# A change to a kernel

A Trainium2 kernel in raw Bass. Each change is traced through the code before it is run; then its result is given, and at the end why.

## The inputs

From the reference program:

~~~python
D_MODEL = 1024
BATCH = 1
SEQ = 512
DEPTH = 1
MIX_WIDTH = D_MODEL
SB_WIDTH = D_MODEL // 2
SB_HEADS = 8
SB_HEAD_DIM = SB_WIDTH // SB_HEADS
POOL_WIDTH = MIX_WIDTH - SB_WIDTH
POOL_WINDOWS = (2, 4, 8, 16)
POOL_GROUPS = len(POOL_WINDOWS)
POOL_GROUP_DIM = POOL_WIDTH // POOL_GROUPS
IN_WIDTH = 3 * SB_WIDTH + POOL_WIDTH
D_FF = -(-8 * D_MODEL // (3 * 256)) * 256
Q_BLOCK = 128
N_MOD = 6
EPS = 1e-6
CHUNK = 64
SSD_EXPAND = 2
SSD_INNER = SSD_EXPAND * D_MODEL
SSD_HEAD_DIM = 64
SSD_HEADS = SSD_INNER // SSD_HEAD_DIM
SSD_GROUPS = 4
SSD_HPG = SSD_HEADS // SSD_GROUPS
SSD_STATE = 128
SSD_CONV = 4
SSD_XBC = SSD_INNER + 2 * SSD_GROUPS * SSD_STATE
SCONV_DIM = D_MODEL
SCONV_K = 3
FFN_HIDDEN = ((8 * D_MODEL + 767) // 768) * 256
IN_SIZES = (SSD_INNER, SSD_XBC, SSD_HEADS, SCONV_DIM, SCONV_DIM, SCONV_DIM, D_MODEL, D_MODEL)
IN_DIM = sum(IN_SIZES)
IN_SPLITS = tuple(int(v) for v in np.cumsum(IN_SIZES)[:-1])
_drawn_inputs = setup_inputs
def setup_inputs(seed=0):
    out = dict(first_inputs(seed))
    for name, value in second_inputs(seed + 1).items():
        if name != "x":
            out[name + "_2"] = value
    return out
def setup_inputs(seed=0):
    import zlib
    import numpy as np
    out = dict(_drawn_inputs(seed))
    spreads = {}
    factors = {'b_cond': 2.863, 'ssd_conv_b_2': 8.0, 'ssd_norm_w_2': 2.842, 'norm_ffn_w_2': 2.799}
    for name, (base, spread) in spreads.items():
        noise = np.random.default_rng([zlib.crc32(name.encode()), seed]).standard_normal(out[name].shape)
        drawn = base * np.exp(spread * noise) if base else spread * noise
        out[name] = __import__('jax').numpy.asarray(drawn.astype(out[name].dtype))
    for name, factor in factors.items():
        out[name] = (out[name] * factor).astype(out[name].dtype)
    return out
~~~

## The kernel

This version passes the check below. Parts that the changes do not touch are left out, as marked.

~~~python
from contextlib import ExitStack
import concourse.bass as bass
from concourse import mybir
F32 = mybir.dt.float32
F32R = mybir.dt.float32r
ALU = mybir.AluOpType
ACT = mybir.ActivationFunctionType
P = 128
T = 512
D = 1024
KT = D // P
FT = 2816 // P
NCH = T // P
EPS = 1e-6
RING = 4
R0 = 4
LEAD = 3
HEADS = 8
# ... lines 19 to 26 left out
QKVU = ["q0", "k0", "v0", "q1", "k1", "v1", "u0", "q2", "k2", "v2", "u1", "q3", "k3", "v3", "u2", "u3"]
EARLY = 4
BETWEEN = [("v1",), ("u0",), ("q2", "k2"), ("v2", "u1"), ("q3", "k3"), ("v3",), ("u2",), ("u3",)]
def nth(kind, p):
# ... lines 31 to 38 stand in the diff
U_GU2, U_DN2, U_END = 212, 256, 288
STEPS = 2 * KT
BESIDE = {0: ("sc", 2), 1: ("sc", 3), 2: ("sc", 4), 3: ("bc", 1), 4: ("sc", 5), 5: ("sc", 6), 6: ("sc", 7), 7: ("bc", 2),
          8: ("pj", 0), 9: ("pj", 1), 10: ("pj", 2), 11: ("bc", 3), 12: ("pj", 3), 13: ("pj", 4), 14: ("pj", 5), 15: ("pj", 6)}
PARTS_OF = {"sc": ("c", "x", "b"), "bc": ("B", "C"), "pj": ("gb", "pj")}
def beside(kind, m):
    return [(part, m) for part in PARTS_OF[kind]]
def mixer_units():
    order = beside("bc", 0) + beside("sc", 0) + beside("sc", 1)
# ... lines 48 to 65 left out
HL_WO = KT + JOINTS * (KT - len(POOL_L))
# ... lines 67 to 86 left out
C, NC = {}, 0
for _n, _k in _CONS:
    C[_n] = NC
    NC += _k
def hybrid_blocks(nc, w8, w22, wcond, wdt, wpool, vecs, cons, atts, sels, xin, out):
# ... lines 92 to 94 left out
    def sem(name):
        return ctx.enter_context(nc.semaphore(name))
    with ctx:
        con = sb("con", [P, NC])
# ... lines 99 to 104 left out
        acum_rows = nc.dram_tensor("acum_rows", (32, T), F32, kind="Internal").ap()
        raw = sb("raw", [P, RING, 1024])
        whi = sb("whi", [P, RING, 1024], F32R)
        wlo = sb("wlo", [P, RING, 1024], F32R)
# ... lines 109 to 116 left out
        gffn = sb("gffn", [P, KT])
        halves = sb("halves", [P, 32])
        def region(build):
            with ExitStack() as s:
                return build(lambda name, shape, dt=F32, stack=s: sb(name, shape, dt, stack))
        def phase_a(a):
# ... lines 123 to 127 left out
            t.update(h1l=a("h1l", [P, KT, T], F32R), mixh=a("mixh", [P, KT, T], F32R),
                     mixl=a("mixl", [P, KT, T], F32R), cond=a("cond", [P, RING, 1024]), macc=a("macc", [P, 2, 1024]),
# ... lines 130 to 133 left out
            t.update(qh=a("qh", [P, 2, T], F32R), kh=a("kh", [P, 2, T], F32R), vT=a("vT", [P, T]), vtok=a("vtok", [P, 2, NCH, P]),
                     pw=a("pw", [P, NZ]),
                     padA=a("padA", [P, 16 + T]), padB=a("padB", [P, 16 + T]), padC=a("padC", [P, 16 + T]),
                     pooled=a("pooled", [P, T]), wp=a("wp", [P, 4, P]))
# ... lines 138 to 153 left out
        mix2, h2h, h2l, fh1, fl1, hth, sqx, sg1, ff1, wdtr = region(phase_f)
# ... lines 155 to 166 left out
        def phase_e(a):
# ... lines 168 to 186 left out
                     cbm=a("cbm", [P, NCH, P]))
            t.update(btok=a("btok", [P, NCH, P]), atg=a("atg", [32, T]),
                     xr=a("xr", [P, 2, 3 + T]), cx=a("cx", [P, 2, T]), th=a("th", [P, T]), xs=a("xs", [P, 2, T]),
# ... lines 190 to 200 stand in the diff
        raw_in = [sem(f"raw_in{j}") for j in range(RING)]
        cond_in = [sem(f"cond_in{j}") for j in range(RING)]
        s_vec, s_con, s_att, s_wp, s_wdt, s_out, out_ready = map(
            sem, ("s_vec", "s_con", "s_att", "s_wp", "s_wdt", "s_out", "out_ready"))
        s_x = [sem(f"s_x{e}") for e in range(2)]
        s_keep, s_back, wd_zero, dtt_ready, dtr_done = map(sem, ("s_keep", "s_back", "wd_zero", "dtt_ready", "dtr_done"))
        hi_ready, lo_ready, unit_used, cond_used = map(sem, ("hi_ready", "lo_ready", "unit_used", "cond_used"))
# ... lines 208 to 214 stand in the diff
        ht_ready, hs_ready, hh_ready, hl_ready, hl_pool, upd_ready, res_ready = map(
            sem, ("ht_ready", "hs_ready", "hh_ready", "hl_ready", "hl_pool", "upd_ready", "res_ready"))
        qkvu_ready, vtr_done, vtok_ready = map(sem, ("qkvu_ready", "vtr_done", "vtok_ready"))
        qkl_ready = sem("qkl_ready")
        late_ready, z_done, az_ready, e_ready, l_ready, sp_ready, sph_ready, spl_ready = map(
            sem, ("late_ready", "z_done", "az_ready", "e_ready", "l_ready", "sp_ready", "sph_ready", "spl_ready"))
        mask_done, cum_done, w_ready, pv_done, mixh_ready, mixl_ready = map(
            sem, ("mask_done", "cum_done", "w_ready", "pv_done", "mixh_ready", "mixl_ready"))
        pad_zero, pstep, pooled_ready, pooly_done, poolh_ready, pooll_ready = map(
            sem, ("pad_zero", "pstep", "pooled_ready", "pooly_done", "poolh_ready", "pooll_ready"))
        gs_ready, us_ready = map(sem, ("gs_ready", "us_ready"))
        mix_ready, sg_ready, ff_ready, fh_ready, fl_ready = map(
            sem, ("mix_ready", "sg_ready", "ff_ready", "fh_ready", "fl_ready"))
        c_ready, pr_ready, cstep, cv_ready, vh_ready, vl_ready, sgb_ready, mrg_ready = map(
            sem, ("c_ready", "pr_ready", "cstep", "cv_ready", "vh_ready", "vl_ready", "sgb_ready", "mrg_ready"))
        xr_ready, tap, conv_ready, bc_ready, dt_done, dt_v, dt_a, acum_done, atok_ready = map(
            sem, ("xr_ready", "tap", "conv_ready", "bc_ready", "dt_done", "dt_v", "dt_a", "acum_done", "atok_ready"))
        cb_done, btr_done, rows_done, rows_ready, cbm_ready, btok_ready = map(
            sem, ("cb_done", "btr_done", "rows_done", "rows_ready", "cbm_ready", "btok_ready"))
# ... lines 234 to 245 left out
        def con_(name, lo=0, n=P, rows=P):
            return con[0:rows, C[name] + lo:C[name] + lo + n]
# ... lines 248 to 278 left out
        def _(sp):
# ... lines 280 to 308 left out
            sp.dma_start(con[:, :], cons[:, :]).then_inc(s_con, 16)
            def load_in(u):
                kind, p = QKVU[u]
                load_unit(u, u % RING, w8_at(4 * int(p) + "qkvu".index(kind)))
# ... lines 313 to 315 left out
                load_scale(0, i)
            load_in(0)
            load_in(1)
# ... lines 319 to 327 stand in the diff
            for u in range(RING, 2 * RING):
                load_in(u)
            for j in range(RING):
                load_cond(16 + j)
            for h in range(HEADS - 1):
# ... lines 333 to 342 left out
            sp.dma_start(wdtr[:, :, :], wdt[:, :, :]).then_inc(s_wdt, 16)
            down(U_DN1, 0)
            def load_rows(s):
# ... lines 346 to 348 left out
                rows = acum_rows[2 * s:2 * s + 2, :].unsqueeze(0).broadcast_to([P, 2, T])
# ... lines 350 to 411 left out
        def _(pe):
            def banks(taken, nb=4):
                n = len(taken)
                def wait(i, j):
                    it, pos = (i, j - nb) if j >= nb else (i - 1, j - nb + n)
                    s, base = taken[pos]
                    each = sum(r[0] is s for r in taken)
# ... lines 419 to 424 left out
            def unit(u, j, oh, ol, k0, n, bank, first=True, last=True, each=None, order=None, late=False):
                pe.wait_ge(hi_ready, u + 1)
                for i, k in enumerate(order or range(n - late)):
                    if each is not None:
                        pe.wait_ge(*each(k))
                    w = slice(k * P, (k + 1) * P)
                    pe.matmul(bank, whi[:, j, w], oh[:, k0 + k, :], start=first and i == 0, stop=False)
                    pe.matmul(bank, whi[:, j, w], ol[:, k0 + k, :], start=False, stop=False)
                pe.wait_ge(lo_ready, u + 1)
                for i, k in enumerate(order or range(n - late)):
                    mm = pe.matmul(bank, wlo[:, j, k * P:(k + 1) * P], oh[:, k0 + k, :], start=False,
                                   stop=last and i == n - 1)
                if late:
                    pe.wait_ge(*each(n - 1))
                    mm = strip(j, oh, ol, k0, n - 1, bank, slice(0, T), False, last)
                mm.then_inc(unit_used, 1)
# ... lines 441 to 462 left out
            def mod_sum(m):
                pe.wait_ge(cond_used, KT * m + KT)
                if m == 2:
                    pe.wait_ge(mod_ready, 3)
                for k in range(KT):
                    mm = pe.matmul(PR[:, 3, KT * m + k:KT * m + k + 1], macc[:, m % 2, k * P:(k + 1) * P],
                                   con_("ones", 0, 1), start=True, stop=True)
                mm.then_inc(msum_done, 1)
            def mod_part(m, ks, used):
                pe.wait_ge(cond_used, used)
                for k in ks:
                    mm = pe.matmul(PR[:, 3, KT * m + k:KT * m + k + 1], macc[:, m, k * P:(k + 1) * P], con_("ones", 0, 1),
                                   start=False, stop=True, skip_group_check=True)
                mm.then_inc(msum_done, 1)
            def early(u, part, other, k, start=False, stop=False):
                return pe.matmul(in_bank(u), part[:, u, k * P:(k + 1) * P], other[:, k, :], start=start, stop=stop)
            def early_pair(ks, between=None):
                for u in range(2):
                    pe.wait_ge(hi_ready, u + 1)
                    for k in ks:
                        if u == 0:
                            pe.wait_ge(*xa_high(k))
                        early(u, whi, mixh, k, start=k == 0)
                pe.wait_ge(lo_ready, 1)
                for k in ks:
                    early(0, wlo, mixh, k)
                for k in ks:
                    pe.wait_ge(xa_low, k + 1)
                    early(1, whi, mixl, k)
                    early(0, whi, mixl, k, stop=k == KT - 1)
                if between is not None:
                    between()
# ... lines 495 to 523 stand in the diff
            pe.wait_ge(s_con, 16)
# ... lines 525 to 535 stand in the diff
                elif u < EARLY + 3:
                    pe.wait_ge(qkl_ready, 2)
                else:
                    pe.wait_ge(qkvu_ready, u - 1)
                    if QKVU[u - 2][0] in "qk":
                        pe.wait_ge(qkl_ready, lows(u - 2))
                if u == EARLY:
                    first_whole(u)
                else:
                    unit(u, u % RING, h1h, h1l, 0, KT, in_bank(u))
            def first_whole(u):
# ... lines 547 to 553 stand in the diff
                for k in range(KT):
                    pe.matmul(in_bank(u), wlo[:, u % RING, k * P:(k + 1) * P], h1h[:, k, :], start=False, stop=False)
                for k in range(KT):
                    pe.wait_ge(hl_ready, k + 1)
                    mm = pe.matmul(in_bank(u), whi[:, u % RING, k * P:(k + 1) * P], h1l[:, k, :], start=False,
                                   stop=k == KT - 1)
                mm.then_inc(unit_used, 1)
            def v_turn(p):
                pe.wait_ge(qkvu_ready, EARLY if p == 0 else nth("v", p) + 1)
                if p >= 1:
                    pe.wait_ge(vtok_ready, p)
                if p >= 2:
                    pe.wait_ge(pooll_ready, p - 1)
# ... lines 567 to 605 left out
            def pool_map(g):
# ... lines 607 to 610 left out
                if g >= 2:
                    pe.wait_ge(pooll_ready, g)
                pe.matmul(PR[:, 2, :], wp[:, g, :], pooled[:, :], start=True, stop=True).then_inc(pooly_done, 1)
# ... lines 614 to 616 left out
            for h in range(HEADS):
# ... lines 618 to 627 left out
                    pool_map(h // 2 - 1)
                if h in (2, 4, 6):
                    mod_sum(1 + h // 2)
# ... lines 631 to 647 stand in the diff
                    pe.wait_ge(mix_ready, R0 + 4 * e + j + 1)
                    if e == 0:
                        pe.wait_ge(lo_ready, u + 1)
# ... lines 651 to 656 left out
                    mm.then_inc(half_done if e == 0 else unit_used, 1)
# ... lines 658 to 680 left out
            def gate_up(first, first_u, hh, hl, ready, gate_taken, up_taken):
                wait = banks([gate_taken, up_taken] * 2)
                with pe.Fori(first, FT // 2) as i:
                    for j in range(4):
                        wait(i, j)
                        unit(4 * i + (first_u + j), j, hh, hl, 0, KT, PR[:, j, :],
                             each=ready if j == 0 else None)
# ... lines 688 to 705 left out
            for e, c in enumerate(HALF):
                for j, (k0, nk) in enumerate(DOWN_K):
# ... lines 708 to 713 left out
                    if e == 1:
                        mm.then_inc(unit_used, 1)
# ... lines 716 to 719 left out
            def mixed(name, oh=None, ol=None, k0=0, each=None):
# ... lines 721 to 726 left out
                unit(u, u % RING, h3h if oh is None else oh, h3l if ol is None else ol, k0, KT, bank(name),
                     first=kind != "A1", last=kind != "A0", each=each)
            def first_units():
                pe.wait_ge(dt_v, 1)
# ... lines 731 to 739 stand in the diff
                            if e == 0 and k == 0:
                                pe.wait_ge(lo_ready, U_SC + j + 1)
                            mm = strip(j, h3h, h3l, 0, k, PR[:, j, :], c, k == 0, k == KT - 1)
                            if e == 1 and k == KT - 1:
                                mm.then_inc(unit_used, 1)
                    if e == 0:
                        x_sum(3)
                        pe.wait_ge(lo_ready, U_SC + 4)
                    for k in range(KT):
                        mm = strip(3, h3h, h3l, 0, k, PR[:, 3, :], c, k == 0, k == KT - 1)
# ... lines 750 to 758 stand in the diff
                for n, m in enumerate(("upto", "after", "ones")):
                    mm = pe.matmul(AX[:, 1, n * P:(n + 1) * P], con_(m), da[:, :, :].rearrange("p c h -> p (c h)"),
                                   start=True, stop=True)
                mm.then_inc(acum_done, 1)
                for c in range(NCH):
                    mm = pe.matmul(AX[0:32, 0, c * P:(c + 1) * P], da[:, c, :], con_("upto"), start=True, stop=True,
                                   skip_group_check=True)
# ... lines 766 to 870 left out
            for j in range(4):
                wait(0, j)
                unit(U_GU2 + j, j, h4h, h4l, 0, KT, PR[:, j, :],
                     each=(lambda k: (hl_ready, HL_WO + k + 1)) if j == 0 else None, late=j == 0)
# ... lines 875 to 906 left out
        def _(act):
            def hi(i, per, c):
                j = c % RING
                if not isinstance(i, int) or per * i + c >= RING:
                    act.wait_ge(unit_used, per * i + (c - RING + 1))
                act.wait_ge(raw_in[j], (per // RING * 16) * i + 16 * (c // RING + 1))
                act.activation(whi[:, j, :], raw[:, j, :], ACT.Copy).then_inc(hi_ready, 1)
# ... lines 914 to 934 left out
            def x_squares(q, ks):
                for k in ks:
                    if k == 0 and q >= 1:
                        act.wait_ge(sqx_done, q)
                    act.wait_ge(res_ready, KT * q + k + 1)
                    act.activation(sqx[:, k, :], x[:, k, HALF[q % 2]], ACT.Square).then_inc(sqx_ready, 1)
            def split_half(q, hh, ks, shift=None):
                for k in ks:
                    act.wait_ge(ht_ready, KT + KT * q + k + 1)
                    h, dst = hth[:, k % RING, :], hh[:, k, HALF[q % 2]]
                    if shift is None:
                        ins = act.activation(dst, h, ACT.Copy)
                    elif k in POOL_L:
                        act.activation(h, h, ACT.Identity, bias=shift(k)).then_inc(hs_ready, 1)
                        act.wait_ge(hs_ready, len(POOL_L) * q + POOL_L.index(k) + 1)
                        ins = act.activation(dst, h, ACT.Copy)
                    else:
                        ins = act.activation(dst, h, ACT.Identity, bias=shift(k))
                    ins.then_inc(hh_ready, 1)
            def h1_high(k):
                act.wait_ge(xa_full, k + 1)
                act.activation(h1h[:, k, :], xn[:, k, :], ACT.Identity, bias=mod[:, k:k + 1]).then_inc(h1_ready, 1)
# ... lines 957 to 969 left out
            hi(0, 4, 0)
            xa(2)
            hi(0, 4, 1)
# ... lines 973 to 991 stand in the diff
                if kind == 0:
                    if p >= 2:
                        act.wait_ge(z_done, 4 * p - 4)
                    ins = act.activation(qh[:, p % 2, :], PR[:, u % 2, :], ACT.Copy, scale=0.125)
# ... lines 996 to 1007 left out
                ins.then_inc(qkvu_ready, 1)
# ... lines 1009 to 1039 left out
            def pool_high(g):
                act.wait_ge(pooly_done, g + 1)
                act.activation(mixh[:, 4 + g, :], PR[:, 2, :], ACT.Copy, scale=vec_("pool_scale", g)).then_inc(
                    poolh_ready, 1)
            def pair_high(p):
                act.wait_ge(pv_done, 2 * p + 2)
                act.activation(mixh[:, p, :], AX[:, 3, :], ACT.Copy).then_inc(mixh_ready, 1)
            act.wait_ge(bias_ready, 2)
            act.activation(kh[:, 0, :], PR[:, 1, :], ACT.Identity, bias=bias[:, 1:2]).then_inc(qkvu_ready, 1)
# ... lines 1049 to 1054 stand in the diff
            act.activation(late[:, :, :], att[:, :, :], ACT.Copy).then_inc(late_ready, 1)
            hi(0, 4, 6)
            in_step(4)
            for h in range(HEADS):
# ... lines 1059 to 1076 left out
            def keep(slot, v, bank, dst, c):
                act.wait_ge(vacc, v)
                act.activation(sq[:, slot, 0:c.stop - c.start], bank[:, c], ACT.Square).then_inc(msq_ready, 1)
                act.activation(dst[:, c], bank[:, c], ACT.Copy).then_inc(mix_ready, 1)
            def out_piece(n):
                m, c = PIECES_OUT[n]
                act.wait_ge(*((half_done, n - 3) if 4 <= n < KT else (unit_used, U_OUT + m + 1)))
                keep(n % 2, V_OUT + max(n - 1, 0), PR[:, m % 4, :], mix1[:, m, :], c)
            def shift1(k):
# ... lines 1086 to 1090 left out
            for n in range(4, KT):
                out_piece(n)
            mix_rms(0)
            out_piece(8)
            hi(0, 4, U_GU1)
# ... lines 1096 to 1107 stand in the diff
            mix_rms(1)
            split_half(0, h2h, (4, 5, 6, 7), shift1)
            x_squares(1, range(KT))
            x_rms(1)
            split_half(1, h2h, range(KT), shift1)
            def feed_forward(n, first_u, sg, ff, fh):
                def pair(i, early=False):
                    for b in range(2):
                        hi(i, 4, first_u + 2 * b + LEAD + (early and b == 0))
                        if n == 1:
                            act.wait_ge(unit_used, 4 * i + (first_u + 2 * b + 1))
# ... lines 1119 to 1125 left out
                        act.activation(tile(fh, 2 * i + b), ff[:, b, :], ACT.Copy).then_inc(fh_ready, 1)
                if n == 1:
                    pair(0, early=True)
# ... lines 1129 to 1137 stand in the diff
                act.wait_ge(*((half_done, 5) if n == KT - 1 else (unit_used, U_DN1 + 4 * m + 4)))
                keep(n % 2, V_DN1 + n - 1, PR[:, (0, 1, 2)[n - 6], :], mix2[:, m, :], c)
            with act.Fori(0, KT // 2 - 1) as i:
                for b in range(2):
                    for j in range(4):
                        hi(i, 8, U_DN1 + 4 * b + j + LEAD)
                    act.wait_ge(unit_used, 8 * i + (U_DN1 + 4 * b + 4))
# ... lines 1145 to 1149 left out
            down_piece(7)
            mix_rms(2)
            hi(0, 4, U_SC)
            x_squares(2, (0, 1))
# ... lines 1154 to 1162 stand in the diff
            hi(0, 4, U_SC + 3)
            split_half(2, h3h, range(3, KT))
            x_squares(3, range(KT))
            x_rms(3)
            split_half(3, h3h, range(KT))
            def ahead(name):
                if AT[name] >= U_SC + 4:
                    hi(0, 4, AT[name] + LEAD)
                act.wait_ge(unit_used, AT[name] + 1)
            def taken(name):
# ... lines 1173 to 1176 left out
                act.activation(xr[:, n % 2, 3:], bank(name), ACT.Copy).then_inc(xr_ready, 1)
# ... lines 1178 to 1182 left out
            def part(name):
# ... lines 1184 to 1189 left out
                if kind == "c":
                    if m >= 2:
                        act.wait_ge(pr_ready, m - 1)
                    act.activation(cb[:, m % 2, :], bank(name), ACT.Copy).then_inc(c_ready, 1)
                elif kind == "b":
                    act.wait_ge(cv_ready, m + 1)
                    act.activation(vh[:, m, :], cv[:, m % 2, :], ACT.Copy).then_inc(vh_ready, 1)
                elif kind == "gb":
                    if m >= 2:
                        act.wait_ge(mrg_ready, m - 1)
                    act.activation(sgb[:, m % 2, :], bank(name), ACT.Sigmoid).then_inc(sgb_ready, 1)
            def v_square(s):
                act.wait_ge(yv_ready, s + 1)
                act.wait_ge(vacc, V_SSD - 1 + s)
# ... lines 1204 to 1210 stand in the diff
            hi(0, 4, U_SC + 5)
            part(("c", 0))
            hi(0, 4, U_SC + 6)
# ... lines 1214 to 1216 left out
            act.activation(ea[:, :], vec[:, V["a_log"]:V["a_log"] + 32], ACT.Exp).then_inc(dt_a, 1)
            act.preload_act_table_set("natural_log_exp_and_others")
            act.wait_ge(dt_v, 4)
            act.activation(dte[:, :, :], dte[:, :, :], ACT.Exp).then_inc(dt_a, 1)
            act.wait_ge(dt_a, 3)
            act.activation(dte[:, :, :], dte[:, :, :], ACT.Ln, bias=1.0).then_inc(dt_a, 1)
# ... lines 1223 to 1321 left out
        def _(dve):
# ... lines 1323 to 1325 left out
            def half_h(q, scale, shift, hh, hl, beside=lambda k: None):
# ... lines 1327 to 1348 left out
            def half_x(q, mix, gate, beside=lambda k: None):
                c = HALF[q % 2]
                dve.wait_ge(r_ready, 2 * q + 2)
                def residual(k):
                    dve.wait_ge(upd_ready, KT * q + k + 1)
                    dve.tensor_tensor(x[:, k, c], x[:, k, c], step_half(q, k), ALU.add).then_inc(res_ready, 1)
                for k in range(KT):
                    if k >= 2:
                        dve.wait_ge(res_ready, KT * q + k - 1)
                    dve.scalar_tensor_tensor(step_half(q, k), mix[:, k, c], gate[:, k:k + 1], r_half(q), ALU.mult,
                                             ALU.mult).then_inc(upd_ready, 1)
                    if k > 0:
                        residual(k - 1)
                    beside(k)
                residual(KT - 1)
            def mod_unit(at):
                j, (m, k) = at % RING, divmod(at, KT) if at >= 2 * KT else (0, at - KT)
                dve.wait_ge(cond_in[j], 16 * (at // RING + 1))
                if k == 0:
                    if m >= 2:
                        dve.wait_ge(msum_done, max(m, 3))
                    ins = dve.tensor_scalar(macc[:, m % 2, :], cond[:, j, :], cvec[:, k:k + 1], None, ALU.mult)
                else:
                    dve.wait_ge(cond_used, at)
                    ins = dve.scalar_tensor_tensor(macc[:, m % 2, :], cond[:, j, :], cvec[:, k:k + 1],
                                                   macc[:, m % 2, :], ALU.mult, ALU.add)
                ins.then_inc(cond_used, 1)
            def mod_scale(e, i):
# ... lines 1377 to 1381 left out
                for a in range(2):
                    part, k = cond[:, j, 512 * a:512 * a + 512], 2 * i + a
# ... lines 1384 to 1390 left out
            def scale(e):
                c = slice(4 * e, 4 * e + 4)
                dve.wait_ge(msum_done, e + 1)
                dve.scalar_tensor_tensor(amix[:, c], PR[:, 3, KT + 4 * e:KT + 4 * e + 4], 1.0, cols("g_mix_pre", 4 * e, 4),
                                         ALU.add, ALU.mult).then_inc(mod_ready, 1)
            def norm_x(k):
                dve.tensor_tensor(xn[:, k, :], x[:, k, :], AX[:, 1, :], ALU.mult).then_inc(ht_ready, 1)
# ... lines 1398 to 1404 left out
            def h1_lower(k):
                dve.wait_ge(h1_ready, k + 1)
                dve.scalar_tensor_tensor(h1l[:, k, :], xn[:, k, :], mod[:, k:k + 1], h1h[:, k, :], ALU.add,
                                         ALU.subtract).then_inc(hl_ready, 1)
# ... lines 1409 to 1422 left out
            xa(3)
            for k in range(4):
                xa_lower(k)
# ... lines 1426 to 1434 stand in the diff
                xa_lower(k)
            for n in range(1, KT):
                mod_unit(KT + n)
            dve.wait_ge(msum_done, 3)
            dve.tensor_scalar(mod[:, 0:KT], PR[:, 3, 0:KT], 1.0, None, ALU.mult).then_inc(mod_ready, 1)
# ... lines 1440 to 1467 stand in the diff
            def mask(h):
                for n, (_, _, blocks) in enumerate(PARTS):
                    dve.wait_ge(z_done, 2 * h + n + 1)
# ... lines 1471 to 1491 left out
            def pooling(g):
                dve.wait_ge(qkvu_ready, nth("u", g) + 1)
                src = padA
                for s in range(g + 1):
                    dst, w = (padB, padC)[s % 2], 1 << s
                    pool_step(dve.tensor_tensor(dst[:, 16:], src[:, 16:], src[:, 16 - w:16 - w + T], ALU.add))
                    dve.wait_ge(pstep, counts["pool"])
                    src = dst
                if g >= 1:
                    dve.wait_ge(pooly_done, g)
                pool_step(dve.scalar_tensor_tensor(pooled[:, :], src[:, 16:], 1.0 / (2 << g), padA[:, 16:], ALU.mult,
                                                   ALU.subtract))
                pool_step(dve.tensor_tensor(pfix[:, :], src[:, 16:32], con_("inv", 16 * g, 16), ALU.mult))
                dve.wait_ge(pstep, counts["pool"])
                dve.tensor_tensor(pooled[:, 0:16], pfix[:, :], padA[:, 16:32], ALU.subtract).then_inc(pooled_ready, 1)
# ... lines 1507 to 1510 left out
            def pair_low(p):
                dve.wait_ge(mixh_ready, p + 1)
                dve.tensor_tensor(mixl[:, p, :], AX[:, 3, :], mixh[:, p, :], ALU.subtract).then_inc(mixl_ready, 1)
            def qk_low(kind, p):
                u = nth(kind, p)
                dve.wait_ge(qkvu_ready, u + 1)
# ... lines 1517 to 1519 left out
                dve.scalar_tensor_tensor(dst[:, p % 2, :], in_bank(u), 0.125 if kind == "q" else 1.0, src[:, p % 2, :],
                                         ALU.mult, ALU.subtract).then_inc(qkl_ready, 1)
            for h in range(HEADS):
# ... lines 1523 to 1525 left out
                if h in (2, 4, 6):
                    pair_low(h // 2 - 1)
                if h == 7:
# ... lines 1529 to 1544 stand in the diff
                dve.wait_ge(msq_ready, per * i + (first + c + 1))
                dve.wait_ge(vacc, per * i + (v0 + c))
                dve.tensor_tensor(ssum[:, :], ssum[:, :], sq[:, slot, :], ALU.add).then_inc(vacc, 1)
# ... lines 1548 to 1552 left out
            def out_piece(n):
                add_piece(PIECES_OUT, n, 0, V_OUT)
# ... lines 1555 to 1561 left out
            dve.tensor_tensor(gffn[:, :], mod[:, 40:48], cols("g_ffn_post"), ALU.mult).then_inc(mod_ready, 1)
            for n in range(4, KT):
                out_piece(n)
# ... lines 1565 to 1572 stand in the diff
                done = FT * (n - 1)
                with dve.Fori(0, FT // 2) as i:
                    for b in range(2):
                        if n == 1:
                            dve.wait_ge(sg_ready, 2 * i + (R0 + done + b + 1))
                            dve.wait_ge(unit_used, 4 * i + (first_u + 2 * b + 2))
                            dve.tensor_tensor(ff[:, b, :], sg[:, b, :], PR[:, 2 * b + 1, :], ALU.mult).then_inc(ff_ready, 1)
                        else:
                            dve.wait_ge(unit_used, 4 * i + (first_u + 2 * b + 1))
# ... lines 1582 to 1584 left out
                            dve.wait_ge(unit_used, 4 * i + (first_u + 2 * b + 2))
# ... lines 1586 to 1588 left out
                            dve.tensor_tensor(ff[:, b, :], ff[:, b, :], sg[:, b, :], ALU.mult).then_inc(ff_ready, 1)
                        dve.wait_ge(fh_ready, 2 * i + (done + b + 1))
                        dve.tensor_tensor(tile(fl, 2 * i + b), ff[:, b, :], tile(fh, 2 * i + b), ALU.subtract).then_inc(
# ... lines 1592 to 1602 stand in the diff
            with dve.Fori(0, KT // 2 - 1) as i:
                for b in range(2):
                    accumulate(i, 2, b, b, N_OUT, V_DN1)
# ... lines 1606 to 1612 stand in the diff
            dve.memset(pr[:, :, 0:2], 0.0).then_inc(pad_zero, 1)
            dve.wait_ge(dt_done, 1)
            dve.memset(xr[:, :, 0:3], 0.0).then_inc(pad_zero, 1)
            dve.wait_ge(pad_zero, 5)
            def conv4(name):
# ... lines 1618 to 1621 left out
                if n >= 2 and CONVS[n - 2][0] != "xs":
                    dve.wait_ge(bc_ready, sum(c[0] != "xs" for c in CONVS[:n - 1]))
                dve.tensor_scalar(cx[:, n % 2, :], xr[:, n % 2, 0:T], vec_("conv_w", chan), vec_("conv_b", chan), ALU.mult,
                                  ALU.add).then_inc(tap, 1)
                for k in (1, 2, 3):
                    dve.wait_ge(tap, 3 * n + k)
                    dve.scalar_tensor_tensor(cx[:, n % 2, :], xr[:, n % 2, k:k + T], vec_("conv_w", chan + 24 * k),
                                             cx[:, n % 2, :], ALU.mult, ALU.add).then_inc(tap if k < 3 else conv_ready, 1)
            def part(name):
# ... lines 1631 to 1713 left out
                dve.scalar_tensor_tensor(xs[:, s % 2, :], th[:, :], 1.0, cx[:, CONVS.index(("xs", s)) % 2, :], ALU.add,
                                         ALU.mult).then_inc(xs_ready, 1)
# ... lines 1716 to 1811 left out
def kernel(**inputs):
# ... lines 1813 to 1822 left out
    z, xs, b_, c_ = (tiles(w2[:, s:s + n]) for s, n in ((0, 2048), (2048, 2048), (4096, 512), (4608, 512)))
# ... lines 1824 to 1868 left out
~~~

## The check

Each version is built for the chip and then run in the instruction-level simulator with its race detector on. The run must end, and the outputs must be finite and agree with the reference within bounds. A version can fail by a data race, a semaphore race, a deadlock, NaN or inf, wrong values, a read of memory that it has not written, or a refusal by the build. The simulator fills memory that was never written with NaN and refuses most reads of bytes that still belong to an earlier tile.

## Change 1, to the kernel above

~~~diff
--- before.py
+++ after.py
@@ -31,8 +31,8 @@
     return QKVU.index(f"{kind}{p}")
 def lows(u):
     return sum(name[0] in "qk" for name in QKVU[:u + 1])
-OUT_K = (0, 1, 2, 4, 5, 6, 7, 3)
-SUMS_OUT = {(1, 7): (0, 1), (2, 2): (2,), (2, 5): (3,), (2, 7): (4,), (3, 0): (5,), (3, 1): (6,), (3, 2): (7,)}
+OUT_K = (0, 1, 2, 4, 5, 6, 3, 7)
+SUMS_OUT = {(1, 7): (0, 1), (2, 2): (2,), (2, 4): (3,), (2, 5): (4,), (2, 6): (5,), (2, 7): (6,), (3, 0): (7,)}
 SUMS_GU1 = {6: (0,), 7: (1, 2)}
 U_IN, U_OUT, U_GU1, U_DN1 = 0, 16, 24, 68
 U_SC, U_WO = 100, 204
@@ -190,11 +190,11 @@
                      xdt=a("xdt", [P, NCH, P]), xde=a("xde", [P, 3, P]), seg=a("seg", [P, 2, NCH, P]),
                      st=a("st", [P, 3, P]))
             with ExitStack() as s:
-                t.update(wdth=a("wdth", [P, 32 * KT + 96], F32R, s), wdtl=a("wdtl", [P, 32 * KT + 96], F32R, s))
+                t.update(wdt2=a("wdt2", [P, 64 * KT + 64], F32R, s), twice=a("twice", [P, 32], F32, s))
             t.update(eab=a("eab", [P, T]), yb=a("yb", [P, T]), gz=a("gz", [P, T]), abc_b=a("abc_b", [P, 2, T]))
             return t.values()
         (x_re, h3h, h3l, yh, vh, vl, cb, pr, cv, yl, yy, mh, ml, sga, ta, sgb, dt, dte, da, dta, ea, atok, toend, dec, cbm,
-         btok, atg, xr, cx, th, xs, xdt, xde, seg, st, wdth, wdtl, eab, yb, gz, abc_b) = region(phase_e)
+         btok, atg, xr, cx, th, xs, xdt, xde, seg, st, wdt2, twice, eab, yb, gz, abc_b) = region(phase_e)
         PR = ctx.enter_context(nc.psum_tensor("PR", [P, 4, T], F32))
         AX = ctx.enter_context(nc.psum_tensor("AX", [P, 4, T], F32))
         AXf = AX[:, :, :].rearrange("p a b -> p (a b)")
@@ -208,7 +208,7 @@
         cvec_ready, mod_ready, msum_done, shift_ready, bias_ready, scale_step = map(
             sem, ("cvec_ready", "mod_ready", "msum_done", "shift_ready", "bias_ready", "scale_step"))
         xa_scalar, xa_vector, xa_low, xa_full, h1_ready = map(sem, ("xa_scalar", "xa_vector", "xa_low", "xa_full", "h1_ready"))
-        bias_rows, rows_taken, bias_done, q_whole = map(sem, ("bias_rows", "rows_taken", "bias_done", "q_whole"))
+        rows_taken, bias_done, q_whole = map(sem, ("rows_taken", "bias_done", "q_whole"))
         sq_ready, sq_used, ss_ready, ln_ready, r_ready = map(sem, ("sq_ready", "sq_used", "ss_ready", "ln_ready", "r_ready"))
         msq_ready, vacc = map(sem, ("msq_ready", "vacc"))
         half_done, sqx_ready, sqx_done = map(sem, ("half_done", "sqx_ready", "sqx_done"))
@@ -319,9 +319,8 @@
             for i in range(4):
                 load_scale(1, i)
             load_in(2)
+            load_in(3)
             for n in range(KT):
-                if n == 4:
-                    load_in(3)
                 load_cond(KT + n, n)
             sp.dma_start(att[:, :, :], atts[:, :, :]).then_inc(s_att, 16)
             sp.dma_start(wp[:, :, :], wpool[:, :, :]).then_inc(s_wp, 16)
@@ -495,29 +494,28 @@
                 pe.wait_ge(lo_ready, 2)
                 for k in ks:
                     early(1, wlo, mixh, k, stop=k == KT - 1)
-            def early_unit(u, between=None):
+            def early_unit(u, ks, between=None):
                 pe.wait_ge(hi_ready, u + 1)
-                for k in range(KT):
+                for k in ks:
                     early(u, whi, mixh, k, start=k == 0)
                     early(u, whi, mixl, k)
                 if between is not None:
                     between()
                 pe.wait_ge(lo_ready, u + 1)
+                for k in ks:
+                    early(u, wlo, mixh, k, stop=k == KT - 1)
+            def shift_rows(u):
+                pe.wait_ge(shift_ready, 2)
                 for k in range(KT):
-                    early(u, wlo, mixh, k, stop=k == KT - 1)
-            def shift_rows():
-                pe.wait_ge(shift_ready, 2)
-                for u in (0, 2):
-                    for k in range(KT):
-                        for part in (whi, wlo):
-                            mm = pe.matmul(AX[0:2, 3, u * P:(u + 2) * P], shifts[:, k, :], part[:, u:u + 2, k * P:(k + 1) * P],
-                                           start=k == 0 and part is whi, stop=k == KT - 1 and part is wlo,
-                                           skip_group_check=True)
-                    mm.then_inc(unit_used, 2)
-            def shift_columns():
-                pe.wait_ge(rows_taken, 1)
-                for u in range(EARLY):
-                    mm = pe.matmul(AX[:, 0, u:u + 1], pooled[0:2, u * P:(u + 1) * P], con_("ones", 0, 1, rows=2), start=True,
+                    for part in (whi, wlo):
+                        mm = pe.matmul(AX[0:2, 3 - u // 2 * 2, 0:2 * P], shifts[:, k, :], part[:, u:u + 2, k * P:(k + 1) * P],
+                                       start=k == 0 and part is whi, stop=k == KT - 1 and part is wlo,
+                                       skip_group_check=True)
+                mm.then_inc(unit_used, 2)
+            def shift_columns(u):
+                pe.wait_ge(rows_taken, u // 2 + 1)
+                for n in (u, u + 1):
+                    mm = pe.matmul(AX[:, 0, n:n + 1], pooled[0:2, n * P:(n + 1) * P], con_("ones", 0, 1, rows=2), start=True,
                                    stop=True, skip_group_check=True)
                 mm.then_inc(bias_done, 1)
             pe.wait_ge(s_vec, 16)
@@ -525,11 +523,15 @@
             pe.matmul(PR[:, 3, 0:16], con_("ident"), vec[:, V["b_cond"]:V["b_cond"] + 16], start=True, stop=True)
             sumsq(range(KT))
             mod_part(1, range(4), 4)
-            early_pair(range(4), between=lambda: mod_part(1, range(4, KT), 8))
+            early_pair(range(4))
+            early_unit(2, range(4))
+            early_unit(3, range(4), between=lambda: mod_part(1, range(4, KT), 8))
             early_pair(range(4, KT))
-            early_unit(2)
-            early_unit(3, between=lambda: mod_part(0, range(KT), 16))
-            shift_rows()
+            early_unit(2, range(4, KT))
+            early_unit(3, range(4, KT), between=lambda: mod_part(0, range(KT), 16))
+            shift_rows(0)
+            shift_rows(2)
+            shift_columns(0)
             def in_unit(u):
                 if u == EARLY:
                     pe.wait_ge(mod_ready, 3)
@@ -547,7 +549,7 @@
                 pe.wait_ge(hi_ready, u + 1)
                 for k in range(KT):
                     if k == 4:
-                        shift_columns()
+                        shift_columns(2)
                     pe.wait_ge(h1_ready, k + 1)
                     pe.matmul(in_bank(u), whi[:, u % RING, k * P:(k + 1) * P], h1h[:, k, :], start=k == 0, stop=False)
                 pe.wait_ge(lo_ready, u + 1)
@@ -631,17 +633,29 @@
                 values(h)
                 if h == 6:
                     pool_map(2)
-            mod_sum(5)
             pool_map(3)
-            for m in range(4):
-                if m == 0:
-                    pe.wait_ge(qkvu_ready, 16)
+            def out_first():
+                pe.wait_ge(qkvu_ready, 16)
+                pe.wait_ge(hi_ready, U_OUT + 1)
+                for i, k in enumerate(OUT_K):
+                    pe.wait_ge(*((mixl_ready, k + 1) if k < 4 else (pooll_ready, k - 3)))
+                    pe.matmul(PR[:, 0, :], whi[:, 0, k * P:(k + 1) * P], mixh[:, k, :], start=i == 0, stop=False)
+                    pe.matmul(PR[:, 0, :], whi[:, 0, k * P:(k + 1) * P], mixl[:, k, :], start=False, stop=False)
+                    if i == 5:
+                        pe.wait_ge(lo_ready, U_OUT + 1)
+                        for k2 in OUT_K[:6]:
+                            pe.matmul(PR[:, 0, :], wlo[:, 0, k2 * P:(k2 + 1) * P], mixh[:, k2, :], start=False, stop=False)
+                for i, k in enumerate(OUT_K[6:]):
+                    mm = pe.matmul(PR[:, 0, :], wlo[:, 0, k * P:(k + 1) * P], mixh[:, k, :], start=False, stop=i == 1)
+                mm.then_inc(unit_used, 1)
+            out_first()
+            for m in range(1, 4):
                 if m == 2:
+                    mod_sum(5)
                     pe.wait_ge(pooll_ready, 4)
                 if m == 3:
                     pe.wait_ge(mod_ready, 4)
-                unit(U_OUT + m, m, mixh, mixl, 0, KT, PR[:, m, :], order=OUT_K,
-                     each=(lambda k: (mixl_ready, k + 1) if k < 4 else (pooll_ready, k - 3)) if m == 0 else None)
+                unit(U_OUT + m, m, mixh, mixl, 0, KT, PR[:, m, :], order=OUT_K)
             for e, c in enumerate(HALF):
                 for j in range(4):
                     u = U_OUT + 4 + j
@@ -731,9 +745,9 @@
                 for e, c in enumerate(HALF):
                     for k in range(KT):
                         pe.wait_ge(*h_low(2 + e, k))
-                        for n, (hx, wx) in enumerate(((h3h, wdth), (h3l, wdth), (h3h, wdtl))):
-                            mm = pe.matmul(AX[:, 1, c], wx[:, 32 * k:32 * k + P], hx[:, k, c], start=k == 0 and n == 0,
-                                           stop=k == KT - 1 and n == 2)
+                        for n, hx in enumerate((h3h, h3l)):
+                            mm = pe.matmul(AX[:, 1, c], wdt2[:, 64 * k:64 * k + P], hx[:, k, c], start=k == 0 and n == 0,
+                                           stop=k == KT - 1 and n == 1)
                         if e == 1 and k == KT - 1:
                             mm.then_inc(dt_done, 1)
                         for j in range(3):
@@ -750,9 +764,10 @@
                 mm.then_inc(unit_used, 1)
             def dt_turn():
                 pe.wait_ge(dtt_ready, 1)
+                pe.wait_ge(wd_zero, 3)
                 for c in range(NCH):
-                    mm = pe.transpose(AX[:, 0, 32 * c:32 * c + 32], sgb[0:32, 0, c * P:(c + 1) * P],
-                                      con_("ident", 0, 32, rows=32))
+                    mm = pe.matmul(AX[:, 0, 32 * c:32 * c + 32], sgb[0:64, 0, c * P:(c + 1) * P], twice[0:64, :],
+                                   start=True, stop=True)
                 mm.then_inc(dtr_done, 1)
             def dt_running():
                 pe.wait_ge(dt_v, 6)
@@ -973,19 +988,19 @@
             for k in range(4):
                 xa_whole(k)
             hi(0, 4, 2)
+            hi(0, 4, 3)
             act.wait_ge(mod_ready, 2)
             for k in range(4, KT):
                 xa(k)
             for k in range(4, KT):
                 xa_whole(k)
-            hi(0, 4, 3)
             act.wait_ge(mod_ready, 3)
             act.activation(shifts[:, :, 0], mod[:, 0:KT], ACT.Copy).then_inc(shift_ready, 1)
-            for k in range(3):
+            for k in range(6):
                 h1_high(k)
             hi(0, 4, 4)
-            for k in range(3, KT):
-                h1_high(k)
+            h1_high(6)
+            h1_high(7)
             def in_result(u):
                 p, kind = int(QKVU[u][1]), "qkvu".index(QKVU[u][0])
                 act.wait_ge(unit_used, u + 1)
@@ -1049,6 +1064,7 @@
             for p in range(2):
                 act.wait_ge(q_whole, p + 1)
                 act.activation(qh[:, p, :], pw[:, p * T:(p + 1) * T], ACT.Copy).then_inc(qkvu_ready, 1)
+            act.wait_ge(bias_ready, 4)
             act.activation(vT[:, :], PR[:, 2, :], ACT.Identity, bias=bias[:, 2:3]).then_inc(qkvu_ready, 1)
             hi(0, 4, 5)
             act.wait_ge(s_att, 16)
@@ -1096,12 +1112,12 @@
             x_squares(0, (0, 1, 2))
             out_piece(9)
             hi(0, 4, U_GU1 + 1)
-            x_squares(0, (3, 4, 5))
-            out_piece(10)
-            x_squares(0, (6, 7))
+            x_squares(0, range(3, KT))
             hi(0, 4, U_GU1 + 2)
             x_rms(0)
-            split_half(0, h2h, (0, 1), shift1)
+            split_half(0, h2h, (0,), shift1)
+            out_piece(10)
+            split_half(0, h2h, (1,), shift1)
             out_piece(11)
             split_half(0, h2h, (2, 3), shift1)
             hi(0, 4, U_GU1 + 3)
@@ -1129,9 +1145,10 @@
                 with act.Fori(1 if n == 1 else 0, FT // 2) as i:
                     pair(i)
             feed_forward(1, U_GU1, sg1, ff1, fh1)
-            act.wait_ge(wd_zero, 2)
+            act.wait_ge(wd_zero, 1)
             act.wait_ge(s_wdt, 16)
-            act.activation(wdth[:, 0:32 * KT], wdtr[:, :, :].rearrange("p a b -> p (a b)"), ACT.Copy).then_inc(dt_a, 1)
+            wdt_high = wdt2[:, 0:64 * KT].rearrange("p (k n) -> p k n", k=KT)[:, :, 0:32]
+            act.activation(wdt_high, wdtr[:, :, :], ACT.Copy).then_inc(dt_a, 1)
             act.preload_act_table_set("natural_log_exp_and_others")
             def down_piece(n):
                 m, c = PIECES_DN[n]
@@ -1154,9 +1171,8 @@
             hi(0, 4, U_SC + 1)
             x_squares(2, (2, 3, 4))
             hi(0, 4, U_SC + 2)
-            x_squares(2, (5,))
+            x_squares(2, (5, 6, 7))
             down_piece(8)
-            x_squares(2, (6, 7))
             x_rms(2)
             mix_rms(3)
             split_half(2, h3h, (0, 1, 2))
@@ -1204,7 +1220,7 @@
                 act.activation(sq[:, s % 2, :], yy[:, s, :], ACT.Square).then_inc(vsq_ready, 1)
             act.wait_ge(pad_zero, 5)
             act.wait_ge(dt_done, 1)
-            act.activation(sgb[0:32, 0, :], AX[0:32, 1, :], ACT.Copy).then_inc(dtt_ready, 1)
+            act.activation(sgb[0:64, 0, :], AX[0:64, 1, :], ACT.Copy).then_inc(dtt_ready, 1)
             taken(("B", 0))
             hi(0, 4, U_SC + 4)
             taken(("C", 0))
@@ -1426,9 +1442,10 @@
             for i in range(4):
                 mod_scale(1, i)
             dve.wait_ge(s_x[1], 16)
-            for k in range(4, KT):
+            norm_x(4)
+            scale(1)
+            for k in range(5, KT):
                 norm_x(k)
-            scale(1)
             dve.wait_ge(mod_ready, 2)
             mod_unit(KT)
             for k in range(4, KT):
@@ -1440,28 +1457,37 @@
             dve.wait_ge(shift_ready, 1)
             dve.wait_ge(mod_ready, 3)
             dve.tensor_tensor(shifts[:, :, 1], mod[:, 0:KT], shifts[:, :, 0], ALU.subtract).then_inc(shift_ready, 1)
-            for k in range(3):
-                h1_lower(k)
-            dve.wait_ge(unit_used, EARLY)
-            dve.tensor_copy(pooled[0:2, :], AX[0:2, 3, :]).then_inc(rows_taken, 1)
-            for k in range(3, 6):
-                h1_lower(k)
-            dve.wait_ge(bias_done, 1)
-            dve.tensor_copy(bias[:, 0:EARLY], AX[:, 0, 0:EARLY]).then_inc(bias_ready, 1)
-            dve.tensor_scalar(bias[:, 4:6], AX[:, 0, 0:EARLY:3], 0.125, None, ALU.mult).then_inc(bias_ready, 1)
-            dve.wait_ge(bias_ready, 2)
+            def rows(u):
+                dve.wait_ge(unit_used, u + 2)
+                dve.tensor_copy(pooled[0:2, u * P:(u + 2) * P], AX[0:2, 3 - u // 2 * 2, 0:2 * P]).then_inc(rows_taken, 1)
+            def columns(u):
+                q = 4 + u // 2
+                dve.wait_ge(bias_done, u // 2 + 1)
+                dve.tensor_copy(bias[:, u:u + 2], AX[:, 0, u:u + 2]).then_inc(bias_ready, 1)
+                dve.tensor_scalar(bias[:, q:q + 1], AX[:, 0, 3 * (u // 2):3 * (u // 2) + 1], 0.125, None, ALU.mult).then_inc(
+                    bias_ready, 1)
+                dve.wait_ge(bias_ready, u + 2)
             def whole_q(p):
                 dve.tensor_scalar(pw[:, p * T:(p + 1) * T], in_bank(3 * p), 0.125, bias[:, 4 + p:5 + p], ALU.mult,
                                   ALU.add).then_inc(q_whole, 1)
             def whole_q_low(p):
                 dve.wait_ge(qkvu_ready, p + 2)
                 dve.tensor_tensor(ql[:, p, :], pw[:, p * T:(p + 1) * T], qh[:, p, :], ALU.subtract).then_inc(qkl_ready, 1)
+            for k in range(3):
+                h1_lower(k)
+            rows(0)
+            h1_lower(3)
+            h1_lower(4)
+            rows(2)
+            h1_lower(5)
+            columns(0)
             whole_q(0)
             h1_lower(6)
             h1_lower(7)
             dve.wait_ge(qkvu_ready, 1)
             dve.scalar_tensor_tensor(kl[:, 0, :], PR[:, 1, :], bias[:, 1:2], kh[:, 0, :], ALU.add,
                                      ALU.subtract).then_inc(qkl_ready, 1)
+            columns(2)
             whole_q(1)
             whole_q_low(0)
             whole_q_low(1)
@@ -1529,16 +1555,22 @@
                     pool_low(2)
                 if h in (2, 4):
                     pooling(h // 2 - 1)
+                if h == HEADS - 1:
+                    break
                 for n in range(16 + 4 * h, 20 + 4 * h):
                     if n == 18 + 4 * h and h in (2, 4):
                         qk_low("q", h // 2 + 1)
                     mod_unit(n)
                 if h in (0, 2, 4):
                     qk_low("k", h // 2 + 1)
-                if h in (6, 7):
-                    pooling(h - 4)
+                if h == 6:
+                    pooling(2)
+            pooling(3)
+            mod_unit(44)
             pair_low(3)
             pool_low(3)
+            for n in range(45, 48):
+                mod_unit(n)
             dve.wait_ge(msum_done, 7)
             dve.tensor_tensor(mod[:, 16:48], PR[:, 3, 16:48], cols("b_cond", 16, 32), ALU.add).then_inc(mod_ready, 1)
             def accumulate(i, per, c, slot, first, v0):
@@ -1565,8 +1597,7 @@
             dve.wait_ge(mod_ready, 7)
             h_1 = (lambda k: affn[:, k:k + 1], lambda k: mod[:, 24 + k:25 + k], h2h, h2l)
             half_x(0, mix1, gmix, lambda k: out_piece({2: 8, 4: 9}[k]) if k in (2, 4) else None)
-            out_piece(10)
-            half_h(0, *h_1, lambda k: out_piece(11) if k == 1 else None)
+            half_h(0, *h_1, lambda k: out_piece(10 + k) if k < 2 else None)
             half_x(1, mix1, gmix)
             half_h(1, *h_1)
             def feed_forward(n, first_u, sg, ff, fh, fl):
@@ -1592,11 +1623,13 @@
                             fl_ready, 1)
             feed_forward(1, U_GU1, sg1, ff1, fh1, fl1)
             dve.wait_ge(unit_used, U_DN1)
-            dve.memset(wdth[:, 32 * KT:].bitcast(F32), 0.0).then_inc(wd_zero, 1)
-            dve.memset(wdtl[:, 32 * KT:].bitcast(F32), 0.0).then_inc(wd_zero, 1)
+            dve.memset(wdt2[:, 64 * KT:].bitcast(F32), 0.0).then_inc(wd_zero, 1)
+            for e in range(2):
+                dve.tensor_copy(twice[32 * e:32 * e + 32, :], con[32 * e:32 * e + 32, C["ident"] + 32 * e:C["ident"] + 32 * e + 32]
+                                ).then_inc(wd_zero, 1)
             dve.wait_ge(dt_a, 1)
-            dve.tensor_tensor(wdtl[:, 0:32 * KT], wdtr[:, :, :].rearrange("p a b -> p (a b)"), wdth[:, 0:32 * KT],
-                              ALU.subtract).then_inc(dt_v, 1)
+            wdt_parts = wdt2[:, 0:64 * KT].rearrange("p (k n) -> p k n", k=KT)
+            dve.tensor_tensor(wdt_parts[:, :, 32:64], wdtr[:, :, :], wdt_parts[:, :, 0:32], ALU.subtract).then_inc(dt_v, 1)
             def down_piece(n):
                 add_piece(PIECES_DN, n, N_OUT, V_DN1)
             dve.memset(ssum[:, :], 0.0).then_inc(vacc, 1)
@@ -1606,7 +1639,8 @@
             down_piece(6)
             down_piece(7)
             h_2 = (lambda k: cols("norm_mix_w_2", k, 1), None, h3h, h3l)
-            half_x(2, mix2, gffn, lambda k: down_piece(8) if k == 6 else None)
+            half_x(2, mix2, gffn)
+            down_piece(8)
             half_h(2, *h_2)
             half_x(3, mix2, gffn)
             half_h(3, *h_2)
~~~

### Trace

1. Hunks in order.
 - `OUT_K`, `SUMS_OUT`: order of k in the out projection and places of the x sums.
 - `wdt2` [P,576], `twice` [P,32] replace `wdth`/`wdtl` (2×352 columns); `bias_rows` goes.
 - SP: `load_in(3)` moves before the cond loads.
 - PE: `early_unit` takes `ks`; `shift_rows(u)` writes AX bank 3 or 1; `shift_columns(u)` writes AX bank 0, columns u and u+1; both are called in two turns.
 - PE: `out_first`; `mod_sum(5)` moves behind unit m=1.
 - PE: dt matmul with `wdt2`; `dt_turn` becomes a matmul with `twice`.
 - ACT: `hi(0,4,3)`, `h1_high`, out and down pieces move; `bias_ready` 4 before `vT`; `wdt_high`; `sgb[0:64]`.
 - DVE: `scale(1)` moves; `rows`, `columns` split; mod units 44 to 47 and the pieces move; `twice` is filled.

2. Space: 576+32=608 columns against 704 before, so the stack shrinks. At k=7 the slice `64*7:64*7+128` ends at 576, the tile's end. The memset fills 512:576, ACT fills columns 0:32 of each 64, DVE fills 32:64. Every column read has a writer.

3. Is the dt arithmetic intact? AX rows 0:32 collect (h3h+h3l)·high and rows 32:64 collect (h3h+h3l)·low. `twice` stacks two 32×32 identities, taken from `con` on matching partitions, so the matmul over 64 rows adds both and transposes. `pe.wait_ge(wd_zero, 3)` covers one memset and two copies, and ACT's `wd_zero` 1 covers the memset. Values hold.

4. Early units: four slots for u=0..3, no reuse. ACT issues hi for 0, 1, 2, 3, 4 in that order, so `hi_ready` u+1 still names unit u. Each group gets `start` at k=0 and `stop` at k=7. Units 2 and 3 on k 0..3 run after `early_pair(range(4))`, which has waited `xa_low` through 4, so `mixh`/`mixl` are there.

5. `shift_rows`: u=0 writes `AX[0:2, 3, 0:256]`, u=2 writes `AX[0:2, 1, 0:256]`. `unit_used` goes to 2, then 4; `rows(0)` waits 2 and `rows(2)` waits 4. While DVE reads bank 3, PE writes bank 1, so these two are apart by bank. Does bank 1 still serve `norm_x`? PE waits `shift_ready` 2, whose increment sits on DVE behind `norm_x(7)`, and VectorE is strict FIFO. That closes bank 1.

6. `shift_columns(0)` waits `rows_taken` 1, writes columns 0,1 of AX bank 0 and raises `bias_done` to 1. DVE's `columns(0)` waits `bias_done` 1 and then reads `AX[:, 0, 0:2]` and `AX[:, 0, 0:1]`. `shift_columns(2)` runs in `first_whole` at k=4: it waits `rows_taken` 2 and writes `AX[:, 0, 2:3]` and `AX[:, 0, 3:4]`. This is the same bank 0, all 128 partitions.

7. Question: is that write behind the reads of `columns(0)`? DVE order is `rows(0)`, `h1_lower(3)`, `h1_lower(4)`, `rows(2)`, `h1_lower(5)`, `columns(0)`. `rows_taken` reaches 2 at `rows(2)`, two places before `columns(0)`, so that wait gives no order.
 Other waits on PE's way: `in_unit(4)` has `mod_ready` 3, raised before the shifts. `hi_ready` 5 comes from ACT's `hi(0, 4, 4)`, after `h1_high(5)`. `h1_ready` 1 to 4 come from ACT. Among ACT's preceding instructions (`h1_high` 0..5, hi 4) nothing waits on `bias_ready`; that wait comes later, before `kh`. So no chain leads from `columns(0)` to PE.

8. The columns differ (0:2 against 2:4), so no byte is shared. The Trainium skill's PSUM page says a TensorE write and a VectorE access in one bank and quadrant at once collide even at disjoint columns, and that guarding must be by bank. Before the change, all four columns were written before one `bias_done`, and only then read. Now a PE write and two DVE reads of AX bank 0 are unordered. ACT's 1024-wide `hi` probably puts PE later in time than the short DVE reads, but no semaphore enforces it.

9. `columns(2)`: waits `bias_done` 2, writes bias 2:4 and 5:6 from column 3; `bias_ready` reaches 4, and `vT` waits 4. `kh` waits 2, which `columns(0)` supplies. Counts fit.

10. `out_first`: `qkvu_ready` 16 frees PR 0. The order 0,1,2,4,5,6,3,7 waits `mixl_ready` 4 and then `pooll_ready` 4; DVE runs `pair_low(3)` and then `pool_low(3)`. The wlo pass covers the first six, then 3 and 7, with one stop. `mod_sum(5)` needs `cond_used` 48: mod units 16..43 come in h 0..6, then 44, then 45..47 with no wait on PE's later work. No cycle. PR 3 is rewritten only after `mod_ready` 4.

11. x sums: `hi(0,4,U_GU1+2)` waits `unit_used` 23 (j=2 done), and sums 3..6 in j=2 need squares that ACT issues earlier. `hi(U_GU1+1)` waits 22, reached before j=2. That closes the cycle here. `out_piece(10)` follows `split_half` for k=0 on ACT and rides beside k=0 on DVE; the body of `half_h` is left out, so the exact place there cannot be judged.

12. Weighing: the rest lines up in counts, shapes and values. One new pair is unordered on the printed lines: PE `shift_columns(2)` against DVE `columns(0)` in AX bank 0. The forecast is a data race of the PSUM bank kind; the doubt is whether the detector goes by order or by actual overlap, and by bank or by bytes.

Verdict before the run: it fails with a data race (chance of passing: 36 in 100).

### Result

The version failed with a data race.

~~~text
PsumBankConflict: PSUM bank conflict (core 0): PE WRITE(AX) and the earlier DVE READ(AX) both use PSUM bank 4, partitions 0-31, and nothing orders them: the earlier instruction is DVE instruction #59 and engine PE is only synchronized with DVE instructions through #56.
Prior Instruction I-9420 : DVE TensorScalarPtr out=[dt.float32@bias_set+4:[[8, 128], [1, 1]]] in=[dt.float32@AX_set:[[2048, 128], [1, 1]], 0.125] op0=AluOpType.mult reverse0=False op1=AluOpType.bypass reverse1=False apply_transpose=False is_tensor_scalar_addr=False is_scalar_tensor_tensor=False is_tensor_tensor_scan=False negate_second_output=False  update:S[bias_ready]++1
Current Instruction I-1053 :  PE Matmult wait:S[rows_taken]>=2 out=[dt.float32@AX_set+2:[[2048, 128], [1, 1]]] in=[dt.float32@con_set:[[576, 2], [1, 1]], dt.float32@pooled_set+256:[[512, 2], [1, 128]]] start_tensor_calc=True stop_tensor_calc=True tile_size=(32, 128) tile_position=(0, 0) 
~~~

## Trying a fix

Steps 6 to 8 found this: the PE write with `wait:S[rows_taken]>=2` at `AX_set+2` is `shift_columns(2)`, and the earlier DVE read, updating `bias_ready`, is the `tensor_scalar` in `columns(0)`. PE needs `bias_ready` 2 before writing bank 0 again, since `rows_taken` 2 comes earlier.

~~~diff
--- before.py
+++ after.py
@@ -550,4 +550,5 @@
                 for k in range(KT):
                     if k == 4:
+                        pe.wait_ge(bias_ready, 2)
                         shift_columns(2)
                     pe.wait_ge(h1_ready, k + 1)
~~~

`bias_ready` 2 is raised by the second AX read of `columns(0)`, so both reads precede the PE write. `columns(0)` needs only `bias_done` 1, `rows` and `h1_ready` up to 6, none of which waits on unit 4, so no cycle forms. Increments 3 and 4 follow `bias_done` 2, hence the new wait. The remaining risk is a second fault in the moved out pieces, the dt matmul or the early banks, whose left-out lines cannot be judged. Chance of passing: 80 in 100.

The patched version passed the check.

The run confirms that `pe.wait_ge(bias_ready, 2)` orders both reads of `columns(0)` before the second turn and the check found no other fault; the patched version was not run on a chip. The patch cures the fault. It gives up an overlap: at k=4 unit 4 now stands behind `h1_lower(5)` and `columns(0)`. No hunk of the change was tested alone.

## Why change 1 failed

The deciding rule is on the Trainium skill's PSUM page: guard PSUM by bank and quadrant, not by address, so column 0 against column 2 does not help. The kernel before the change wrote all four columns before the single `bias_done`, and DVE read only after it.

By the same page, a run on a chip goes wrong when the two coincide: `PSUM_COLLISION`, and mostly wrong data in a colliding read. How often they would coincide was not measured.

The trace in hindsight. Steps 6 and 7 hold and decided it, and step 8 supplied the bank rule. The failing run settles the doubt in step 12: the detector reports missing order and goes by bank, since columns 0 and 2 share no byte. Step 8's remark that `hi` "probably puts PE later" was a guess, and did not matter. Step 11 rests partly on left-out lines (the body of `half_h`, and the loop that reads `SUMS_OUT`). Step 2's "the stack shrinks" holds only for the inner `ExitStack`: it is released before `eab`, `yb`, `gz` and `abc_b` are allocated, and these take 2560 columns, so the space that `phase_e` needs at its peak does not fall. That had no part in the failure. The patched version keeps the moves that steps 10 and 11 weighed, and no second fault showed in its run.

To carry over. When one batch of PSUM writes followed by one read is split into two turns in the same bank and quadrant, check that the second turn's TensorE write is ordered, directly or through other waits, behind the end of the first turn's VectorE read. Disjoint columns of one bank and quadrant do not replace that wait.
